# A change to a kernel

A Trainium2 kernel in Tile for eight cores. Each change is traced through the code before it is run; then its result is given, and at the end why.

## The inputs

From the reference program:

~~~python
D_MODEL = 2048
BATCH = 1
SEQ = 256
DEPTH = 2
N_EVEN = (DEPTH + 1) // 2
N_ODD = DEPTH // 2
RMS_EPS = 1e-6
HG_HEADS = 8
HG_KDIM = 128
HG_VDIM = D_MODEL // 2 // HG_HEADS
HG_CHUNK = 64
HG_K_TOTAL = HG_HEADS * HG_KDIM
HG_V_TOTAL = HG_HEADS * HG_VDIM
SB_HEADS = 8
SB_HEAD_DIM = D_MODEL // 2 // SB_HEADS
SB_BLOCK = 128
SB_TOTAL = SB_HEADS * SB_HEAD_DIM
AB_SIZES = (HG_K_TOTAL, HG_K_TOTAL, HG_V_TOTAL, HG_V_TOTAL, SB_TOTAL, SB_TOTAL, SB_TOTAL)
AB_IN_DIM = sum(AB_SIZES)
AB_SPLITS = tuple(int(v) for v in np.cumsum(AB_SIZES)[:-1])
MIX_WIDTH = HG_V_TOTAL + SB_TOTAL
POOL_WINDOWS = (2, 4, 8, 16)
N_POOL_GROUPS = len(POOL_WINDOWS)
POOL_GROUP = D_MODEL // N_POOL_GROUPS
FFN_HIDDEN = -(-8 * D_MODEL // (3 * 256)) * 256
kernel_name = 'hgrn2_stickbreak_pool_hybrid'
_drawn_inputs = setup_float32
def setup_float32(seed: int = 0) -> dict:
    key = jax.random.key(0)
    ks = jax.random.split(key, 14)
    f32 = jnp.float32
    nrm = lambda k, shape, fan_in: jax.random.normal(k, shape, f32) * (fan_in ** -0.5)
    return {
        'x': jax.random.normal(ks[0], (BATCH, SEQ, D_MODEL), f32),
        'mix_norm': 1.0 + 0.02 * jax.random.normal(ks[1], (DEPTH, D_MODEL), f32),
        'ffn_norm': 1.0 + 0.02 * jax.random.normal(ks[2], (DEPTH, D_MODEL), f32),
        'final_norm': 1.0 + 0.02 * jax.random.normal(ks[3], (D_MODEL,), f32),
        'ab_w_in': nrm(ks[4], (N_EVEN, D_MODEL, AB_IN_DIM), D_MODEL),
        'lb_logits': 0.1 * jax.random.normal(ks[5], (N_EVEN + 1, HG_K_TOTAL), f32),
        'hg_out_norm': 1.0 + 0.02 * jax.random.normal(ks[6], (N_EVEN, HG_VDIM), f32),
        'ab_w_out': nrm(ks[7], (N_EVEN, MIX_WIDTH, D_MODEL), MIX_WIDTH),
        'pool_w': nrm(ks[8], (N_ODD, N_POOL_GROUPS, POOL_GROUP, POOL_GROUP), POOL_GROUP),
        'pool_scale': 1.0 + 0.02 * jax.random.normal(ks[9], (N_ODD, D_MODEL), f32),
        'ffn_w_gate': nrm(ks[10], (DEPTH, D_MODEL, FFN_HIDDEN), D_MODEL),
        'ffn_w_up': nrm(ks[11], (DEPTH, D_MODEL, FFN_HIDDEN), D_MODEL),
        'ffn_w_down': nrm(ks[12], (DEPTH, FFN_HIDDEN, D_MODEL), FFN_HIDDEN),
    }
def setup_float32(seed=0):
    import zlib
    import numpy as np
    out = dict(_drawn_inputs(seed))
    spreads = {}
    factors = {'mix_norm': 2.741,
     'ffn_norm': 3.272,
     'final_norm': 2.939,
     'lb_logits': 8.0,
     'hg_out_norm': 6.301,
     'pool_scale': 4.78}
    for name, (base, spread) in spreads.items():
        noise = np.random.default_rng([zlib.crc32(name.encode()), seed]).standard_normal(out[name].shape)
        drawn = base * np.exp(spread * noise) if base else spread * noise
        out[name] = __import__('jax').numpy.asarray(drawn.astype(out[name].dtype))
    for name, factor in factors.items():
        out[name] = (out[name] * factor).astype(out[name].dtype)
    return out
def setup_inputs():
    return {k: jnp.asarray(v).astype(jnp.bfloat16) for k, v in setup_float32(0).items()}
~~~

## The kernel

This version passes the check below. Parts that the changes do not touch are left out, as marked.

~~~python
import numpy as np
import ml_dtypes
import concourse.bass as bass
from concourse import mybir
BF = mybir.dt.bfloat16
F32 = mybir.dt.float32
U16 = mybir.dt.uint16
ALU = mybir.AluOpType
ACT = mybir.ActivationFunctionType
AX = mybir.AxisListType
D = 2048
EPS = 1e-6
FMIN = 2.75e-5
SYNC = mybir.DependencyInfo(mybir.DependencyClass.Sync, mybir.DependencyReason.DATA)
ALL8 = ("core_a", "core_b", "hbm")
def input_shard_spec():
    return {
        "ab_w_out": (None, None, ALL8),
        "ffn_norm": (None, ALL8),
        "final_norm": (ALL8,),
        "lb_logits": (None, ALL8),
        "pool_w": (None, ("core_a", "core_b"), None, "hbm"),
# ... lines 23 to 27 left out
    }
def _constants():
    i = np.arange(128)
    ident = np.eye(128, dtype=np.float32)
    neg = np.where(i[:, None] >= i[None, :], -1e9, 0.0)
    cb = np.concatenate([ident, neg], axis=1).astype(ml_dtypes.bfloat16)
    upper = -(i[:, None] >= i[None, :]).astype(np.float32)
    cf = upper
    mask = (i[:, None] <= i[None, :]).astype(np.uint16)
    band = np.zeros((4, 128, 3, 128), np.float32)
    for g, w in enumerate((2, 4, 8, 16)):
        d = i[None, :] - i[:, None]
        inw = (d >= 0) & (d < w)
        band[g, :, 0] = inw / np.minimum(i + 1, w)[None, :] - ident
        band[g, :, 1] = inw / w - ident
        band[g, :, 2] = (d + 128 < w) / w
    return cb, cf, mask, band
def kernel(tc, ins, outs):
    nc = tc.nc
    out = outs[0]
    cb_np, cf_np, mask_np, band_np = _constants()
    cb_d = nc.inline_tensor(cb_np, name="cb_d")
    cf_d = nc.inline_tensor(cf_np, name="cf_d")
    mask_d = nc.inline_tensor(mask_np, name="mask_d")
    band_d = nc.inline_tensor(band_np, name="band_d")
    pid = nc.sync.partition_id()
    pid_v = nc.vector.partition_id()
    pid_a = nc.scalar.partition_id()
    pid_g = nc.gpsimd.partition_id()
    import contextlib
    with contextlib.ExitStack() as es:
        cp = es.enter_context(tc.sbuf_pool(name="cp", bufs=1))
        tp = es.enter_context(tc.sbuf_pool(name="tp", bufs=2))
        pp = es.enter_context(tc.psum_pool(name="pp", bufs=8))
        early_stack = es.enter_context(contextlib.ExitStack())
        ep = early_stack.enter_context(tc.sbuf_pool(name="ep", bufs=1))
        w = ep.tile([128, 16, 896], BF, name="w")
        at = early_stack.enter_context(tc.sbuf_pool(name="at", bufs=2))
        def ps(shape, dt=F32):
            return pp.tile(shape, dt, name="ps", tag="ps")
        KS = list(range(0, 16, 2)) + list(range(1, 16, 2))
        inflight = []
        def wload(out_, in_, after=(), depth=3):
            d = nc.sync.dma_start(out=out_, in_=in_)
            for o in ([inflight[-depth]] if len(inflight) >= depth else []) + list(after):
                tc.add_manual_dep(d.ins, o.ins.name,
                                  SYNC, reason="pace")
            inflight.append(d)
        x = ins["x"][0]
        cb = cp.tile([128, 256], BF, name="cb")
        nc.scalar.dma_start(out=cb[:], in_=cb_d[:, :])
        ident, negm = cb[:, 0:128], cb[:, 128:256]
        xs = [ep.tile([128, D], BF, name=f"xs{h}", tag=f"xs{h}") for h in range(2)]
        for i in range(2):
            nc.sync.dma_start(out=xs[0][:, 1024 * i:1024 * i + 1024], in_=x[0:128, 1024 * i:1024 * i + 1024])
        prm = ep.tile([16, 128], BF, name="prm")
        prm2 = ep.tile([8, 128], BF, name="prm2")
        nc.scalar.dma_start(out=prm[0:16, :], in_=ins["mix_norm"][0].rearrange("(a b) -> a b", b=128))
        nc.gpsimd.dma_start(out=prm2[0:4, :], in_=ins["ffn_norm"].rearrange("l (a b) -> (l a) b", b=128))
        nc.gpsimd.dma_start(out=prm2[4:6, :], in_=ins["lb_logits"][:, :])
        nc.gpsimd.dma_start(out=prm2[6:7, :], in_=ins["hg_out_norm"][:, :])
        nc.scalar.preload_act_table_set("natural_log_exp_and_others")
        wv = ins["ab_w_in"][0].rearrange("(k p) n -> p k n", p=128)
        for k in (0, 2, 4, 6, 8, 10, 12, 14, 15):
            e = k + (2 if k < 14 else 1)
            nc.sync.dma_start(out=w[:, k:e, :], in_=wv[:, k:e, :])
        nc.sync.dma_start(out=xs[1][:], in_=x[128:256, :])
        cf = cp.tile([128, 3, 128], F32, name="cf")
        nc.sync.dma_start(out=cf[:, 0], in_=cf_d[:, :])
        nc.gpsimd.memset(cf[:, 1], -1.0)
        nc.gpsimd.memset(cf[:, 2], 1.0)
        upper, nones, ones_f = (cf[:, i] for i in range(3))
        hmask = cp.tile([128, 128], U16, name="hmask")
        nc.sync.dma_start(out=hmask[:], in_=mask_d[:, :])
        xo = cp.tile([128, 2, 256], BF, name="xo")
        nc.sync.dma_start(out=xo[:], in_=x.rearrange("(h t) d -> t h d", h=2)[:, :, bass.ds(pid * 256, 256)])
        wo = cp.tile([128, 16, 256], BF, name="wo")
        def gu_pieces(l, tiles):
            return [(tiles[k // 2][:, k % 2, i, :], ins[n][l].rearrange("(k p) n -> p k n", p=128)[:, k, :])
                    for k in KS for i, n in enumerate(("ffn_w_gate", "ffn_w_up"))]
        def load(pieces, n, after=(), depth=4):
            for _ in range(min(n, len(pieces))):
                wload(*pieces.pop(0), after, depth=depth)
        def pack_lo(gul, k):
            nc.vector.tensor_copy(gul[1][:, k], gul[0][k // 2][:, k % 2, :, 640:704])
        def load_wd(l, t):
            v = ins["ffn_w_down"][l]
            for j in range(5):
                for n in range(0, 2048, 1024):
                    wload(t[j][:, n:n + 1024], v[128 * j:128 * j + 128, n:n + 1024], depth=4)
            for two in range(2):
                wload(t[5][64 * two:64 * two + 64, 0:1024], v[640:704, 1024 * two:1024 * two + 1024], depth=5)
            return t
        G1 = [cp.tile([128, 8, 260], BF, name=f"G1{h}") for h in range(2)]
        G2 = [cp.tile([128, 2080], BF, name=f"G2{h}") for h in range(2)]
        G4, G5, G7 = G1, G2, G1
        RS = [cp.tile([128, 2048], BF, name=f"RS{h}") for h in range(2)]
        PR = [cp.tile([128, 8, 128], BF, name=f"PR{h}") for h in range(2)]
        shared = [t[:] for t in G1 + G2 + RS + PR]
        with tc.collective(replica_groups=[list(range(8))], shared_outs=shared, sems=24) as cc:
            sems = iter(cc.sems)
            def send(dst, src):
                s = next(sems)
                n = cc.remote_dma_broadcast_einops(dst[:].bitcast(F32), src.bitcast(F32), remote_sem=s, repeat="R p f -> S p R f")
                cc.wait_inc(s, n, acquire=[dst[:]])
            def scatter(dst, src):
                s = next(sems)
                n = cc.remote_dma_broadcast_einops(dst, src, remote_sem=s, rearrange="R p S f -> S p R f")
                cc.wait_inc(s, n, acquire=[dst])
            onesb = cp.tile([128, 128], BF, name="onesb")
            nc.vector.memset(onesb[:], 1.0)
            stg = [ep.tile([128, 8, 128], BF, name=f"stg{h}") for h in range(2)]
            atts = [ep.tile([128, 128], BF, name=f"atts{h}") for h in range(2)]
            pay1 = [ep.tile([128, 256], BF, name=f"pay1{h}") for h in range(2)]
            for h in range(2):
                nc.gpsimd.memset(stg[h][:], 0.0)
                nc.gpsimd.memset(atts[h][:], 0.0)
            khats = [ep.tile([128, 8, 128], BF, name=f"khat{h}") for h in range(2)]
            for h in range(2):
                nc.gpsimd.memset(khats[h][:], 0.0)
            pf = cp.tile([128, 32], F32, name="pf")
            sc = cp.tile([128, 16], F32, name="sc")
            mx, e0, e1, sm, lb, ob, nob, xmin, epsv, mhalf = (sc[:, i:i + 1] for i in range(10))
            nc.vector.memset(epsv, EPS)
            nc.vector.memset(mhalf, -0.5)
            def params0():
                pt = ps([128, 32], BF)
                nc.tensor.transpose(pt[:, 0:16], prm[:], ident[0:16, 0:16])
                nc.vector.tensor_copy(pf[:, 0:16], pt[:, 0:16])
            def params():
                pt = ps([128, 32], BF)
                nc.tensor.transpose(pt[:, 0:7], prm2[0:7, :], ident[0:7, 0:7])
                nc.vector.tensor_copy(pf[:, 16:23], pt[:, 0:7])
                nc.vector.tensor_tensor(mx, pf[:, 20:21], pf[:, 21:22], op=ALU.max)
                nc.vector.tensor_scalar(mx, mx, -1.0, None, op0=ALU.mult)
                nc.scalar.activation(e0, pf[:, 20:21], ACT.Exp, bias=mx)
                nc.scalar.activation(e1, pf[:, 21:22], ACT.Exp, bias=mx)
                nc.vector.tensor_tensor(sm, e0, e1, op=ALU.add)
                nc.vector.reciprocal(sm, sm)
                nc.vector.tensor_tensor(lb, e0, sm, op=ALU.mult)
                nc.vector.tensor_tensor(ob, e1, sm, op=ALU.mult)
                nc.vector.tensor_scalar(nob, ob, -1.0, None, op0=ALU.mult)
                nc.vector.tensor_scalar(xmin, lb, -1.0, FMIN, op0=ALU.mult, op1=ALU.add)
                nc.vector.tensor_scalar(xmin, xmin, 1.8e-35, None, op0=ALU.max)
                nc.scalar.activation(xmin, xmin, ACT.Ln)
            hgn = pf[:, 22:23]
            def rstd_of(ssq, name):
                ms = tp.tile([128, 1], F32, name="ms" + name, tag="ms")
                nc.vector.tensor_scalar(ms[:], ssq, 1.0 / D, EPS, op0=ALU.mult, op1=ALU.add)
                r = cp.tile([128, 1], F32, name="rstd" + name)
                nc.gpsimd.tensor_tensor(r[:], ms[:], mhalf, op=ALU.pow)
                return r
            hT = [ep.tile([128, 16, 128], BF, name=f"hT{h}") for h in range(2)]
            def rstd_x(h):
                sq = tp.tile([128, 2], F32, name="sqx")
                junk = tp.tile([128, 1024], BF, name="junk", tag="st")
                junk2 = tp.tile([128, 1024], BF, name="junk2", tag="act")
# ... lines 185 to 188 left out
                ss = tp.tile([128, 1], F32, name="ssx")
                nc.vector.tensor_tensor(ss[:], sq[:, 0:1], sq[:, 1:2], op=ALU.add)
                r = tp.tile([128, 1], F32, name="rx")
# ... lines 192 to 200 left out
                def by_dve(c0, q):
                    nc.vector.tensor_tensor(hT[h][:, q:q + 3, :], pt[c0][:, q - c0:q - c0 + 3, :],
                                            pf[:, q:q + 3].unsqueeze(2).to_broadcast([128, 3, 128]), op=ALU.mult)
# ... lines 204 to 211 left out
            Rx = [ep.tile([128, 1, 128], F32, name=f"Rx{h}") for h in range(2)]
            def norm_x(h):
                r = yield from rstd_x(h)
                dg = tp.tile([128, 128], F32, name="dg")
                nc.vector.tensor_scalar(dg[:], ident, r[:], None, op0=ALU.mult)
                yield
                pr = ps([128, 128])
                nc.tensor.matmul(pr[:], ones_f, dg[:], start=True, stop=True)
                nc.vector.tensor_copy(Rx[h][:, 0, :], pr[:])
            def warm(n):
                p = ps([128, 512])
                for _ in range(n):
                    nc.tensor.matmul(p[:, 0:128], onesb[:], onesb[:], start=True, stop=True)
# ... lines 225 to 241 left out
            def proj(h):
                pj = [ps([128, 4, 128]) for _ in range(2)]
                for k in range(16):
                    for j in range(7):
                        nc.tensor.matmul(pj[j // 4][:, j % 4, :], w[:, k, 128 * j:128 * j + 128], hT[h][:, k, :],
                                         start=k == 0 and j % 4 == 0, stop=k == 15 and j in (3, 6), skip_group_check=True)
                        if j == 3 or j == 6:
                            yield
                done = evac_all(h, pj)
                scatter(PR[h][:], stg[h][:])
                for d in done:
                    tc.add_manual_dep(cc.triggers[-1].ins, d.ins.name, SYNC, reason="both engines' slots")
            rslot_v = {s: nc.vector.snap((pid_v + 8 * s) // 7) for s in (1, 4, 5)}
            rslot_g = {s: nc.gpsimd.snap((pid_g + 8 * s) // 7) for s in (0, 2, 3, 6)}
            kkg = [ep.tile([128, 128], F32, name=f"kk{h}") for h in range(2)]
            gc = [ep.tile([128, 128], F32, name=f"gc{h}") for h in range(2)]
            iv = [ep.tile([128, 2, 128], BF, name=f"iv{h}") for h in range(2)]
            kbs = [ep.tile([128, 128], BF, name=f"kbs{h}") for h in range(2)]
            def flat(t):
                return t[:].rearrange("p r f -> p (r f)")
            def section(h, s, slots):
                return PR[h][:, bass.ds(slots[s], 1), :]
            def attention(h, side=iter(())):
                n = h + 1
                x3 = at.tile([128, 3, 128], BF, name="x3")
                qk = at.tile([128, 128], BF, name="qk")
                vt = at.tile([128, 2, 128], BF, name="vt")
                R = Rx[h]
# ... lines 270 to 273 left out
                for i, s in ((1, 0), (2, 3)):
                    nc.gpsimd.tensor_tensor(x3[:, i:i + 1, :], section(h, s, rslot_g), R[:], op=ALU.mult)
                nc.gpsimd.tensor_tensor(vt[:, 0:1, :], section(h, 2, rslot_g), R[:], op=ALU.mult)
                nc.gpsimd.tensor_tensor(vt[:, 1:2, :], section(h, 6, rslot_g), R[:], op=ALU.mult)
                sg = at.tile([128, 3, 128], F32, name="sg3")
                def sigmoid(i, step):
                    f, kw = ((ACT.Exp, dict(scale=-1.0)), (ACT.Ln, dict(bias=1.0)), (ACT.Exp, dict(scale=-1.0)))[step]
                    nc.scalar.activation(sg[:, i], (sg if step else x3)[:, i], f, **kw)
                sigmoid(0, 0)
                l1 = at.tile([128, 2, 128], F32, name="l1")
                nc.scalar.activation(l1[:, 0], sg[:, 0], ACT.Ln, scale=lb, bias=1.0)
                nc.scalar.activation(l1[:, 1], sg[:, 0], ACT.Ln, bias=1.0)
                nc.scalar.activation(sg[:, 0], l1[:, 1], ACT.Exp, scale=-1.0)
                pz = ps([128, 2, 128])
                for b in range(n):
                    nc.tensor.matmul(pz[:, b, :], kbs[b][:], qk[:], start=b == 0, stop=False)
                    if b == h:
                        nc.tensor.matmul(pz[:, b, :], ident, negm, start=False, stop=True)
                nc.vector.tensor_scalar(x3[:, 1:3, :], x3[:, 1:3, :], -80.0, None, op0=ALU.max)
                next(side, None)
                za = at.tile([128, 2, 128], F32, name="za")
                sigmoid(1, 0)
                nc.scalar.activation(za[:, 0:n], pz[:, 0:n], ACT.Abs)
                g = gc[h]
                nc.vector.tensor_tensor_scan(g[:], l1[:, 0], l1[:, 1], 0.0, op0=ALU.add, op1=ALU.subtract)
                yield
                pv = ps([128, 2, 128], BF)
                for i in range(2):
                    nc.tensor.transpose(pv[:, i, :], vt[:, i, :], ident)
                g3 = g[:].rearrange("p (b s) -> p b s", s=16)
                gm = at.tile([128, 8, 16], F32, name="gm")
                nc.vector.tensor_tensor(gm[:], g3, g3[:, :, 7:8].to_broadcast([128, 8, 16]), op=ALU.subtract)
                db = at.tile([128, 8, 8], F32, name="db")
                nc.vector.tensor_tensor(db[:], g3[:, :, 7:8].to_broadcast([128, 8, 8]),
                                        g3[:, :, 7].unsqueeze(1).to_broadcast([128, 8, 8]), op=ALU.subtract)
                kk = kkg[h]
                nc.vector.tensor_scalar(kk[:], sg[:, 0, :], nob, ob, op0=ALU.mult, op1=ALU.add)
                nc.vector.tensor_scalar(db[:], db[:], 0.0, None, op0=ALU.min)
                ek = at.tile([128, 128], F32, name="ek")
                nc.scalar.activation(ek[:], gm[:].rearrange("p b s -> p (b s)"), ACT.Exp, scale=-1.0)
                nc.vector.tensor_tensor(ek[:], ek[:], kk[:], op=ALU.mult)
                nc.vector.tensor_copy(iv[h][:], pv[:])
# ... lines 316 to 320 left out
                eq = at.tile([128, 128], F32, name="eq")
                nc.scalar.activation(eq[:], gm[:].rearrange("p b s -> p (b s)"), ACT.Exp)
                if h == 1:
                    eb = at.tile([128, 128], F32, name="eb", bufs=1)
# ... lines 325 to 327 left out
                def make_khat(*ids):
                    for i in ids:
                        e = nc.gpsimd if i < 5 else nc.vector
                        m = i + 1
                        e.tensor_tensor(khat[:, i, 0:16 * m].rearrange("p (b s) -> p b s", s=16), e3[:, 0:m],
                                        db[:, i, 0:m].unsqueeze(2).to_broadcast([128, m, 16]), op=ALU.mult)
                make_khat(0, 7, 1, 6, 2)
                spl = at.tile([128, 2, 128], F32, name="spl")
                nc.vector.scalar_tensor_tensor(spl[:, 0:n], pz[:, 0:n], 0.0, za[:, 0:n], op0=ALU.max, op1=ALU.add)
                make_khat(3, 4)
                qs = at.tile([128, 128], F32, name="qs")
                nc.vector.tensor_tensor(qs[:], sg[:, 1, :], x3[:, 1, :], op=ALU.mult)
                make_khat(5)
                qh = at.tile([128, 128], BF, name="qh")
                nc.vector.tensor_tensor(qh[:], eq[:], qs[:], op=ALU.mult)
                next(side, None)
                if h == 1:
                    qi = at.tile([128, 128], BF, name="qi", bufs=1)
# ... lines 346 to 351 left out
                wt = at.tile([128, 2, 128], BF, name="wt")
# ... lines 353 to 359 left out
                if h == 1:
                    pb = ps([128, 128])
                    nc.tensor.matmul(pb[:], ka[0][:], qi[:], start=True, stop=True)
                    ab = at.tile([128, 128], BF, name="ab", bufs=1)
# ... lines 364 to 376 left out
                sq = at.tile([128, 128], BF, name="sqo", bufs=1)
                nc.scalar.activation(sq[:], po[:], ACT.Square)
                gs = at.tile([128, 128], F32, name="gs", bufs=1)
                nc.vector.scalar_tensor_tensor(gs[:], x3[:, 2, :], hgn, sg[:, 2, :], op0=ALU.mult, op1=ALU.mult)
                og = at.tile([128, 128], F32, name="og", bufs=1)
# ... lines 382 to 385 left out
                lr = at.tile([128, 128], F32, name="lr", bufs=1)
# ... lines 387 to 390 left out
                if h == 0:
                    ea = at.tile([128, 128], F32, name="ea", bufs=1)
                    nc.scalar.activation(ea[:], gc[0][:], ACT.Exp, scale=-1.0, bias=gc[0][:, 127:128])
                    nc.vector.tensor_tensor(ka[0][:], ea[:], kkg[0][:], op=ALU.mult)
            ka = [ep.tile([128, 128], BF, name="ka")]
            x1T = [cp.tile([128, 2, 128], BF, name=f"x1T{h}") for h in range(2)]
            def dmajor(mm, xT, gcol, G, pre=None):
                sq = tp.tile([128, 2, 128], BF, name="sqd")
                pay = tp.tile([128, 260], BF, name="pay")
                px = [ps([128, 128]) for _ in range(2)]
                if pre:
                    for m in range(2):
                        pre(px[m][:], m)
                    yield
                for m in range(2):
                    mm(px[m][:], m)
                    if m == 1:
                        nc.scalar.activation(sq[:, m], px[m][:], ACT.Square)
                    d = nc.vector.tensor_scalar(pay[:, 128 * m:128 * m + 128], px[m][:], pf[:, gcol + m:gcol + m + 1], None, op0=ALU.mult)
                    if m == 0:
                        marks["pay"] = d
                        send(G[:, 0:1024].rearrange("p (r f) -> p r f", r=8), pay[:, 0:128])
                        nc.scalar.activation(sq[:, m], px[m][:], ACT.Square)
                    yield
                pss = ps([128, 2])
                for m in range(2):
                    nc.tensor.matmul(pss[:, m:m + 1], sq[:, m, :], onesb[:, 0:1], start=True, stop=True)
                nc.vector.tensor_copy(pay[:, 256:260].bitcast(F32), pss[:])
                send(G[:, 1024:2080].rearrange("p (r f) -> p r f", r=8), pay[:, 128:260])
                for m in range(2):
                    nc.scalar.copy(xT[:, m], px[m][:])
            def gathered_rstd(G, name):
                ss = tp.tile([128, 1], F32, name="ssg")
                sums = (G[:].bitcast(F32)[:, :, 128:130] if len(G.shape) == 3 else
                        G[:, 1024:2080].bitcast(F32).rearrange("p (r f) -> p r f", r=8)[:, :, 64:66])
                nc.vector.tensor_reduce(ss[:], sums, axis=AX.XY, op=ALU.add)
                return rstd_of(ss[:], name)
            def outproj(h):
                def half(p, m, a):
                    for r in range(8):
                        nc.tensor.matmul(p, wo[:, 8 * a + r, 128 * m:128 * m + 128], flat(G1[h])[:, 1024 - 1024 * a + 128 * r:1152 - 1024 * a + 128 * r],
                                         start=False, stop=(r == 7 and a == 0))
                def pre(p, m):
                    nc.tensor.matmul(p, xo[:, h, 128 * m:128 * m + 128], ident, start=True, stop=False)
                    half(p, m, 1)
                yield from dmajor(lambda p, m: half(p, m, 0), x1T[h], 16, G2[h], pre)
            def ffn(l, h, G, gul, wd, stream=False):
                gu, lo = gul
                dg = tp.tile([128, 128], F32, name="dg")
                def rstd():
                    rs = gathered_rstd(G, f"f{l}{h}")
                    nc.vector.tensor_scalar(dg[:], ident, rs[:], None, op0=ALU.mult)
                if not stream:
                    rstd()
                R = cp.tile([128, 1, 128], F32, name=f"R{l}{h}", tag=f"R{h}")
                act = tp.tile([128, 6, 128], BF, name="act")
                banks = {}
                def evac_gu(j):
                    pg_ = banks.pop(j)
                    t = tp.tile([128, 2, 128], BF, name="gut")
                    sg = tp.tile([128, 128], BF, name="sg")
                    if j < 5:
                        nc.vector.tensor_tensor(t[:], pg_, R[:].to_broadcast([128, 2, 128]), op=ALU.mult)
                        nc.scalar.activation(sg[:], t[:, 0, :], ACT.Silu)
                        nc.vector.tensor_tensor(act[:, j, :], sg[:], t[:, 1, :], op=ALU.mult)
                    else:
                        nc.vector.tensor_tensor(t[:, 0, :], pg_[:, 0, :], R[:, 0, :], op=ALU.mult)
                        nc.scalar.activation(sg[64:128, :], t[0:64, 0, :], ACT.Silu)
                        nc.vector.tensor_tensor(act[64:128, j, :], sg[64:128, :], t[64:128, 0, :], op=ALU.mult)
                        nc.vector.tensor_tensor(act[0:64, j, :], sg[64:128, :], t[64:128, 0, :], op=ALU.mult)
                def gu_mm(p, j, k, **kw):
                    rhs = G[:, 1024 + 132 * (k // 2):1152 + 132 * (k // 2)] if k % 2 else G[:, 64 * k:64 * k + 128]
                    if j == 10:
                        nc.tensor.matmul(p, lo[:, k].rearrange("p a b -> p (a b)"), rhs, **kw)
                    else:
                        nc.tensor.matmul(p, gu[k // 2][:, k % 2, j % 2, 128 * (j // 2):128 * (j // 2) + 128], rhs, **kw)
                def make_R():
                    pr = ps([128, 128])
                    nc.tensor.matmul(pr[:], ones_f, dg[:], start=True, stop=True)
                    nc.vector.tensor_copy(R[:, 0, :], pr[:])
                if stream:
# ... lines 472 to 486 left out
                    for b in range(3):
                        hi = min(4 * b + 4, 11)
                        for j in range(4 * b, hi):
                            for k in last if j < 10 else KS[12:]:
                                gu_mm(pb[b][:, j % 4, :], j, k, start=False, stop=k == last[1] and j == hi - 1, skip_group_check=True)
                        yield
                        for u in range(2 * b, (hi + 1) // 2):
                            banks[u] = pb[b][:, 2 * u % 4:min(2 * u % 4 + 2, hi - 4 * b), :]
                            evac_gu(u)
                else:
                    for n, j in enumerate((0, 1, 2, 5, 3, 4)):
                        pg_ = ps([128, 2, 128])
                        banks[j] = pg_[:]
                        for i in range(2 if j < 5 else 1):
                            for k in KS:
                                gu_mm(pg_[:, i, :], 2 * j + i, k, start=k == 0, stop=k == 15)
                            if n == 1 and i == 0:
                                make_R()
                                evac_gu(0)
                            if (i == 1 or j == 5) and n:
                                evac_gu(j)
                            yield
                st = tp.tile([128, 2048], BF, name="st")
                pd = [ps([128, 512]) for n in range(4)]
                def leftover():
                    for n in (0, 2, 1, 3):
                        lo_p = 64 * (n // 2)
                        nc.tensor.matmul(pd[n][:], act[lo_p:lo_p + 64, 5, :], wd[5][lo_p:lo_p + 64, 512 * (n % 2):512 * (n % 2) + 512], start=not stream, stop=stream)
                if stream:
                    for j in range(5):
                        for n in range(4):
                            nc.tensor.matmul(pd[n][:], act[:, j, :], wd[j][:, 512 * n:512 * n + 512], start=j == 0, stop=False)
                        yield
                if not stream:
                    leftover()
                if not stream:
                    for n in range(2):
                        for j in range(4):
                            nc.tensor.matmul(pd[n][:], act[:, j, :], wd[j][:, 512 * n:512 * n + 512], start=False, stop=False)
                        yield
                else:
                    leftover()
                for n in range(4):
                    for j in range(4 if n < 2 else 0, 0 if stream else 5):
                        nc.tensor.matmul(pd[n][:], act[:, j, :], wd[j][:, 512 * n:512 * n + 512], start=False, stop=j == 4)
                    if n % 2:
                        nc.scalar.copy(st[:, 512 * n:512 * n + 512], pd[n][:])
                    else:
                        nc.vector.tensor_copy(st[:, 512 * n:512 * n + 512], pd[n][:])
                    if n:
                        yield
                scatter(RS[h][:].rearrange("p (r f) -> p r f", r=8), st[:].rearrange("p (r f) -> p r f", r=8))
            def reduced(h, xT, grow, G, keep):
                px = [ps([128, 128]) for m in range(2)]
                for m in range(2):
                    nc.tensor.matmul(px[m][:], xT[:, m, :], ident, start=True, stop=False)
                rv = RS[h][:].rearrange("p (r f) -> p r f", r=8)
                s4 = tp.tile([128, 4, 256], BF, name="s4")
                nc.vector.tensor_tensor(s4[:, 0:2], rv[:, 0:2], rv[:, 2:4], op=ALU.add)
                if keep is not None:
                    nc.vector.tensor_tensor(s4[:, 2:4], rv[:, 4:6], rv[:, 6:8], op=ALU.add)
                    terms = [s4[:, r] for r in range(4)]
                else:
                    terms = [rv[:, r] for r in range(4, 8)] + [s4[:, r] for r in range(2)]
                yield
                for r, t in enumerate(terms):
                    for m in range(2):
                        nc.tensor.matmul(px[m][:], ident, t[:, 128 * m:128 * m + 128], start=False, stop=r == len(terms) - 1)
                pay = tp.tile([128, 260], BF, name="payt")
                j2 = tp.tile([128, 256], BF, name="j2")
                for m in range(2):
                    nc.scalar.activation(j2[:, 128 * m:128 * m + 128], px[m][:], ACT.Square, accum_out=pay[:, 256 + 2 * m:258 + 2 * m].bitcast(F32))
                    nc.vector.tensor_tensor(pay[:, 128 - 128 * m:256 - 128 * m], px[1 - m][:], grow[:, 128 - 128 * m:256 - 128 * m], op=ALU.mult)
                send(G, pay[:])
                if keep is not None:
                    for m in range(2):
                        nc.scalar.copy(keep[:, 128 * m:128 * m + 128], px[m][:])
            def run(gen):
                for _ in gen:
                    pass
            def weave(main, side, at_):
                at_ = list(at_)
                for u, _ in enumerate(main):
                    while at_ and at_[0] <= u + 1:
                        at_.pop(0)
                        next(side, None)
                run(side)
            ET = mybir.EngineType
            engines = {ET.PE, ET.DVE, ET.Activation, ET.Pool}
            def script(order, **gens):
                for c in order:
                    next(gens[c], None)
# ... lines 579 to 592 left out
            gu0 = [cp.tile([128, 2, 2, 704], BF, name=f"gu0{c}", tag=f"gu0{c}") for c in range(8)]
            gup = gu_pieces(0, gu0)
            gu0 = gu0, cp.tile([128, 16, 2, 64], BF, name="gul0", tag="gul")
            load(gup, 9)
            tx, n1 = transpose_x(1), norm_x(1)
            next(tx)
            a0, p1 = attention(0, tx), proj(1)
            script("pppppppp" "a" "pp" "a" "pppppppp" "a" "a" "n" "p" "a" "a" "pp" "a", a=a0, p=p1, n=n1)
            run(a0)
            load(gup, 2, [marks["lr"]])
            next(n1)
            run(p1)
            load(gup, 1, [marks["evac"]])
            o0 = outproj(0)
            next(o0)
            next(n1)
            warm(8)
            next(o0)
            load(gup, 32, [marks["pay"]])
            next(o0)
            run(n1)
            run(o0)
            wd0 = []
            a1, f0 = attention(1), ffn(0, 0, G2[0], gu0, wd0, stream=True)
            script("a" "f" "a" "fff" "a" "f" "a" "f" "a" "a" "f" "a", a=a1, f=f0)
            run(a1)
# ... lines 619 to 621 left out
            wd0 += load_wd(0, [lp.tile([128, 2048 if j < 5 else 1024], BF, name=f"wd0{j}") for j in range(6)])
            band = cp.tile([128, 3, 128], F32, name="band")
            wload(band[:], band_d[bass.ds(pid // 2, 1), :, :, :].rearrange("o p a b -> p (o a) b"), depth=6)
            pw = cp.tile([128, 4, 256], BF, name="pw")
            wload(pw[:], ins["pool_w"][0, 0].rearrange("(c p) n -> p c n", p=128), depth=6)
            prow = cp.tile([128, 3, 256], BF, name="prow")
            wload(prow[:, 0, :], ins["mix_norm"][1:2, bass.ds(pid * 256, 256)].partition_broadcast(128), depth=6)
            wload(prow[:, 1, :], ins["pool_scale"][0:1, :].partition_broadcast(128), depth=6)
            wload(prow[:, 2, :], ins["final_norm"].rearrange("(a b) -> a b", a=1).partition_broadcast(128), depth=6)
            gu1 = [lp.tile([128, 2, 2, 704], BF, name=f"gu1{c}") for c in range(8)]
            load(gu_pieces(1, gu1), 32, depth=5)
            gu1 = gu1, cp.tile([128, 16, 2, 64], BF, name="gul1", tag="gul")
            x2 = [cp.tile([128, 256], BF, name=f"x2{h}") for h in range(2)]
            x3T = [cp.tile([128, 2, 128], BF, name=f"x3T{h}") for h in range(2)]
            xg = [cp.tile([128, 2, 256], BF, name=f"xg{h}") for h in range(2)]
            rs4 = [None, None]
            def poolmix(h):
                yield from reduced(h, x1T[h], prow[:, 0, :], G4[h], x2[h])
                yield
                rs4[h] = gathered_rstd(G4[h], f"p{h}")
                nc.vector.tensor_copy(xg[h][:], G4[h][:, bass.ds((pid_v // 2) * 2, 2), 0:256])
                bs = tp.tile([128, 2, 128], BF, name="bs")
                nc.vector.tensor_scalar(bs[:, 0, :], band[:, h, :], rs4[h][:], None, op0=ALU.mult)
                if h == 1:
                    nc.vector.tensor_scalar(bs[:, 1, :], band[:, 2, :], rs4[0][:], None, op0=ALU.mult)
                yield
                pq_ = ps([128, 4, 128])
                for c in range(4):
                    sl = slice(128 * (c % 2), 128 * (c % 2) + 128)
                    nc.tensor.matmul(pq_[:, c, :], xg[h][:, c // 2, sl], bs[:, 0, :], start=True, stop=h == 0)
                    if h == 1:
                        nc.tensor.matmul(pq_[:, c, :], xg[0][:, c // 2, sl], bs[:, 1, :], start=False, stop=True)
                pl = tp.tile([128, 4, 128], BF, name="pl")
                nc.vector.tensor_copy(pl[:, 0:2], pq_[:, 0:2])
                nc.scalar.copy(pl[:, 2:4], pq_[:, 2:4])
                yield
                def mm(p, m):
                    nc.tensor.matmul(p, x2[h][:, 128 * m:128 * m + 128], ident, start=True, stop=False)
                    for c in range(4):
                        nc.tensor.matmul(p, pw[:, c, 128 * m:128 * m + 128], pl[:, c, :], start=False, stop=c == 3)
                yield from dmajor(mm, x3T[h], 18, G5[h])
            def finish(h):
                yield from reduced(h, x3T[h], prow[:, 2, :], G7[h], None)
                yield
                ot = tp.tile([128, 8, 256], BF, name="ot", tag="st")
                ov = out[0, 128 * h:128 * h + 128, :].rearrange("p (a b) -> p a b", a=8)
                if h == 0:
                    rs = gathered_rstd(G7[h], f"o{h}")
                    nc.vector.tensor_scalar(ot[:], G7[h][:, :, 0:256], rs[:], None, op0=ALU.mult)
                    nc.sync.dma_start(out=ov, in_=ot[:])
                else:
                    ss = tp.tile([128, 1], F32, name="ssg")
                    nc.vector.tensor_reduce(ss[:], G7[h][:].bitcast(F32)[:, :, 128:130], axis=AX.XY, op=ALU.add)
                    rs = tp.tile([128, 1], F32, name="rx")
                    nc.scalar.activation(rs[:], ss[:], ACT.Ln, scale=1.0 / D, bias=epsv)
                    nc.scalar.activation(rs[:], rs[:], ACT.Exp, scale=-0.5)
                    for q in range(0, 8, 4):
                        nc.vector.tensor_scalar(ot[:, q:q + 3], G7[h][:, q:q + 3, 0:256], rs[:], None, op0=ALU.mult)
                        nc.scalar.activation(ot[:, q + 3], G7[h][:, q + 3, 0:256], ACT.Copy, scale=rs[:])
                        (nc.scalar if q else nc.sync).dma_start(out=ov[:, q:q + 4], in_=ot[:, q:q + 4])
            o1 = outproj(1)
            script("foffoofo", f=f0, o=o1)
            run(f0)
            nc.vector.tensor_tensor(pw[:], pw[:], prow[:, 1:2, :].to_broadcast([128, 4, 256]), op=ALU.mult)
            weave(ffn(0, 1, G2[1], gu0, wd0), poolmix(0), (3, 5, 8, 10, 11, 11, 12))
            wd1 = load_wd(1, [cp.tile([128, 2048 if j < 5 else 1024], BF, name=f"wd1{j}", tag=f"gu0{j}") for j in range(6)])
            weave(ffn(1, 0, G5[0], gu1, wd1, stream=True), poolmix(1), (5, 6, 11, 13, 14, 14, 16))
            weave(ffn(1, 1, G5[1], gu1, wd1), finish(0), (3, 5, 9))
            tc.keep_in_program_order(nc.scalar.preload_act_table_set("natural_log_exp_and_others"))
            f1 = finish(1)
            next(f1)
            warm(24)
            run(f1)
~~~

## The check

Each version is built for the chip and then run in the instruction-level simulator with its race detector on. The run must end, and the outputs must be finite and agree with the reference within bounds. A version can fail by a data race, a semaphore race, a deadlock, NaN or inf, wrong values, a read of memory that it has not written, or a refusal by the build. The simulator fills memory that was never written with NaN and refuses most reads of bytes that still belong to an earlier tile. Tile gives a tile its slot at its first write; tiles of one tag take their slots in the order in which the code first writes them, while other ready work may be reordered; a deadlock over slots is found when the kernel is built.

## Change 1, to the kernel above

~~~diff
--- before.py
+++ after.py
@@ -31,9 +31,6 @@
     ident = np.eye(128, dtype=np.float32)
     neg = np.where(i[:, None] >= i[None, :], -1e9, 0.0)
     cb = np.concatenate([ident, neg], axis=1).astype(ml_dtypes.bfloat16)
-    upper = -(i[:, None] >= i[None, :]).astype(np.float32)
-    cf = upper
-    mask = (i[:, None] <= i[None, :]).astype(np.uint16)
     band = np.zeros((4, 128, 3, 128), np.float32)
     for g, w in enumerate((2, 4, 8, 16)):
         d = i[None, :] - i[:, None]
@@ -41,14 +38,12 @@
         band[g, :, 0] = inw / np.minimum(i + 1, w)[None, :] - ident
         band[g, :, 1] = inw / w - ident
         band[g, :, 2] = (d + 128 < w) / w
-    return cb, cf, mask, band
+    return cb, band
 def kernel(tc, ins, outs):
     nc = tc.nc
     out = outs[0]
-    cb_np, cf_np, mask_np, band_np = _constants()
+    cb_np, band_np = _constants()
     cb_d = nc.inline_tensor(cb_np, name="cb_d")
-    cf_d = nc.inline_tensor(cf_np, name="cf_d")
-    mask_d = nc.inline_tensor(mask_np, name="mask_d")
     band_d = nc.inline_tensor(band_np, name="band_d")
     pid = nc.sync.partition_id()
     pid_v = nc.vector.partition_id()
@@ -93,14 +88,12 @@
             nc.sync.dma_start(out=w[:, k:e, :], in_=wv[:, k:e, :])
         nc.sync.dma_start(out=xs[1][:], in_=x[128:256, :])
         cf = cp.tile([128, 3, 128], F32, name="cf")
-        nc.sync.dma_start(out=cf[:, 0], in_=cf_d[:, :])
+        nc.gpsimd.tensor_scalar(cf[:, 0], negm, -1.0, None, op0=ALU.max)
         nc.gpsimd.memset(cf[:, 1], -1.0)
         nc.gpsimd.memset(cf[:, 2], 1.0)
         upper, nones, ones_f = (cf[:, i] for i in range(3))
         hmask = cp.tile([128, 128], U16, name="hmask")
-        nc.sync.dma_start(out=hmask[:], in_=mask_d[:, :])
         xo = cp.tile([128, 2, 256], BF, name="xo")
-        nc.sync.dma_start(out=xo[:], in_=x.rearrange("(h t) d -> t h d", h=2)[:, :, bass.ds(pid * 256, 256)])
         wo = cp.tile([128, 16, 256], BF, name="wo")
         def gu_pieces(l, tiles):
             return [(tiles[k // 2][:, k % 2, i, :], ins[n][l].rearrange("(k p) n -> p k n", p=128)[:, k, :])
@@ -155,6 +148,7 @@
                 nc.tensor.transpose(pt[:, 0:16], prm[:], ident[0:16, 0:16])
                 nc.vector.tensor_copy(pf[:, 0:16], pt[:, 0:16])
             def params():
+                nc.vector.scalar_tensor_tensor(hmask[:], negm, 0.0, ident, op0=ALU.is_ge, op1=ALU.add)
                 pt = ps([128, 32], BF)
                 nc.tensor.transpose(pt[:, 0:7], prm2[0:7, :], ident[0:7, 0:7])
                 nc.vector.tensor_copy(pf[:, 16:23], pt[:, 0:7])
@@ -291,6 +285,7 @@
                         nc.tensor.matmul(pz[:, b, :], ident, negm, start=False, stop=True)
                 nc.vector.tensor_scalar(x3[:, 1:3, :], x3[:, 1:3, :], -80.0, None, op0=ALU.max)
                 next(side, None)
+                nc.gpsimd.tensor_copy(xo[:, h:h + 1, :], xs[h][:].rearrange("p (r f) -> p r f", r=8)[:, bass.ds(pid_g, 1), :])
                 za = at.tile([128, 2, 128], F32, name="za")
                 sigmoid(1, 0)
                 nc.scalar.activation(za[:, 0:n], pz[:, 0:n], ACT.Abs)
@@ -434,7 +429,7 @@
                     nc.tensor.matmul(p, xo[:, h, 128 * m:128 * m + 128], ident, start=True, stop=False)
                     half(p, m, 1)
                 yield from dmajor(lambda p, m: half(p, m, 0), x1T[h], 16, G2[h], pre)
-            def ffn(l, h, G, gul, wd, stream=False):
+            def ffn(l, h, G, gul, wd, stream=False, split=False):
                 gu, lo = gul
                 dg = tp.tile([128, 128], F32, name="dg")
                 def rstd():
@@ -508,34 +503,49 @@
                             yield
                 st = tp.tile([128, 2048], BF, name="st")
                 pd = [ps([128, 512]) for n in range(4)]
+                def wdn(j, n):
+                    p0, p1 = (0, 128) if j < 5 else (64 * (n % 2), 64 * (n % 2) + 64) if split else (64 * (n // 2), 64 * (n // 2) + 64)
+                    if split:
+                        v = wd[j][p0:p1].rearrange("p (r m f) -> p r m f", m=2, f=128)
+                        return v[:, 4 * (n % 2) if j < 5 else 0:4 * (n % 2) + 4 if j < 5 else 4, n // 2]
+                    c = 512 * (n if j < 5 else n % 2)
+                    return wd[j][p0:p1, c:c + 512]
                 def leftover():
-                    for n in (0, 2, 1, 3):
-                        lo_p = 64 * (n // 2)
-                        nc.tensor.matmul(pd[n][:], act[lo_p:lo_p + 64, 5, :], wd[5][lo_p:lo_p + 64, 512 * (n % 2):512 * (n % 2) + 512], start=not stream, stop=stream)
+                    for n in ((0, 1, 2, 3) if split else (0, 2, 1, 3)):
+                        lo_p = 64 * (n % 2) if split else 64 * (n // 2)
+                        nc.tensor.matmul(pd[n][:], act[lo_p:lo_p + 64, 5, :], wdn(5, n), start=not stream, stop=stream)
                 if stream:
                     for j in range(5):
                         for n in range(4):
-                            nc.tensor.matmul(pd[n][:], act[:, j, :], wd[j][:, 512 * n:512 * n + 512], start=j == 0, stop=False)
+                            nc.tensor.matmul(pd[n][:], act[:, j, :], wdn(j, n), start=j == 0, stop=False)
                         yield
                 if not stream:
                     leftover()
                 if not stream:
                     for n in range(2):
                         for j in range(4):
-                            nc.tensor.matmul(pd[n][:], act[:, j, :], wd[j][:, 512 * n:512 * n + 512], start=False, stop=False)
+                            nc.tensor.matmul(pd[n][:], act[:, j, :], wdn(j, n), start=False, stop=False)
                         yield
                 else:
                     leftover()
                 for n in range(4):
                     for j in range(4 if n < 2 else 0, 0 if stream else 5):
-                        nc.tensor.matmul(pd[n][:], act[:, j, :], wd[j][:, 512 * n:512 * n + 512], start=False, stop=j == 4)
-                    if n % 2:
+                        nc.tensor.matmul(pd[n][:], act[:, j, :], wdn(j, n), start=False, stop=j == 4)
+                    if split and n == 3:
+                        c1 = nc.vector.tensor_copy(st[:, 1536:1792], pd[n][:, 0:256])
+                        c2 = nc.scalar.copy(st[:, 1792:2048], pd[n][:, 256:512])
+                        tc.declare_no_dep(c2.ins, c1.ins, reason="both only read the bank")
+                    elif n % 2:
                         nc.scalar.copy(st[:, 512 * n:512 * n + 512], pd[n][:])
                     else:
                         nc.vector.tensor_copy(st[:, 512 * n:512 * n + 512], pd[n][:])
+                    if split and n % 2:
+                        sl = slice(512 * n - 512, 512 * n + 512)
+                        scatter(RS[h][:, sl].rearrange("p (r f) -> p r f", r=8), st[:, sl].rearrange("p (r f) -> p r f", r=8))
                     if n:
                         yield
-                scatter(RS[h][:].rearrange("p (r f) -> p r f", r=8), st[:].rearrange("p (r f) -> p r f", r=8))
+                if not split:
+                    scatter(RS[h][:].rearrange("p (r f) -> p r f", r=8), st[:].rearrange("p (r f) -> p r f", r=8))
             def reduced(h, xT, grow, G, keep):
                 px = [ps([128, 128]) for m in range(2)]
                 for m in range(2):
@@ -608,7 +618,7 @@
             next(n1)
             warm(8)
             next(o0)
-            load(gup, 32, [marks["pay"]])
+            load(gup, 32, [marks["pay"]], depth=5)
             next(o0)
             run(n1)
             run(o0)
@@ -665,20 +675,43 @@
                 yield
                 ot = tp.tile([128, 8, 256], BF, name="ot", tag="st")
                 ov = out[0, 128 * h:128 * h + 128, :].rearrange("p (a b) -> p a b", a=8)
-                if h == 0:
-                    rs = gathered_rstd(G7[h], f"o{h}")
-                    nc.vector.tensor_scalar(ot[:], G7[h][:, :, 0:256], rs[:], None, op0=ALU.mult)
-                    nc.sync.dma_start(out=ov, in_=ot[:])
-                else:
-                    ss = tp.tile([128, 1], F32, name="ssg")
-                    nc.vector.tensor_reduce(ss[:], G7[h][:].bitcast(F32)[:, :, 128:130], axis=AX.XY, op=ALU.add)
-                    rs = tp.tile([128, 1], F32, name="rx")
-                    nc.scalar.activation(rs[:], ss[:], ACT.Ln, scale=1.0 / D, bias=epsv)
-                    nc.scalar.activation(rs[:], rs[:], ACT.Exp, scale=-0.5)
-                    for q in range(0, 8, 4):
-                        nc.vector.tensor_scalar(ot[:, q:q + 3], G7[h][:, q:q + 3, 0:256], rs[:], None, op0=ALU.mult)
-                        nc.scalar.activation(ot[:, q + 3], G7[h][:, q + 3, 0:256], ACT.Copy, scale=rs[:])
-                        (nc.scalar if q else nc.sync).dma_start(out=ov[:, q:q + 4], in_=ot[:, q:q + 4])
+                rs = gathered_rstd(G7[h], f"o{h}")
+                nc.vector.tensor_scalar(ot[:], G7[h][:, :, 0:256], rs[:], None, op0=ALU.mult)
+                nc.sync.dma_start(out=ov, in_=ot[:])
+            def finish_split(h):
+                pay = tp.tile([128, 260], BF, name="payt")
+                j2 = tp.tile([128, 256], BF, name="j2")
+                G = flat(G7[h])
+                px = [ps([128, 128]) for m in range(2)]
+                for m in range(2):
+                    nc.tensor.matmul(px[m][:], x3T[h][:, m, :], ident, start=True, stop=False)
+                for m in range(2):
+                    cols = slice(128 * m, 128 * m + 128)
+                    rv = RS[h][:, 1024 * m:1024 * m + 1024].rearrange("p (r f) -> p r f", r=8)
+                    s2 = tp.tile([128, 2, 128], BF, name="s2")
+                    nc.vector.tensor_tensor(s2[:], rv[:, 0:2], rv[:, 2:4], op=ALU.add)
+                    terms = [rv[:, r] for r in range(4, 8)] + [s2[:, r] for r in range(2)]
+                    for r, t in enumerate(terms):
+                        nc.tensor.matmul(px[m][:], ident, t, start=False, stop=r == 5)
+                    nc.scalar.activation(j2[:, cols], px[m][:], ACT.Square, accum_out=pay[:, 256 + 2 * m:258 + 2 * m].bitcast(F32))
+                    nc.vector.tensor_tensor(pay[:, cols], px[m][:], prow[:, 2, cols], op=ALU.mult)
+                    if m == 0:
+                        send(G[:, 0:1024].rearrange("p (r f) -> p r f", r=8), pay[:, 0:128])
+                        yield
+                send(G[:, 1024:2080].rearrange("p (r f) -> p r f", r=8), pay[:, 128:260])
+                ot = tp.tile([128, 8, 256], BF, name="ot", tag="st")
+                ov = out[0, 128 * h:128 * h + 128, :].rearrange("p (a b) -> p a b", a=8)
+                g0 = G[:, 0:1024].rearrange("p (r f) -> p r f", r=8)
+                g1 = G[:, 1024:2080].rearrange("p (r f) -> p r f", r=8)
+                ss = tp.tile([128, 1], F32, name="ssg")
+                nc.vector.tensor_reduce(ss[:], G[:, 1024:2080].bitcast(F32).rearrange("p (r f) -> p r f", r=8)[:, :, 64:66], axis=AX.XY, op=ALU.add)
+                rs = tp.tile([128, 1], F32, name="rx")
+                nc.scalar.activation(rs[:], ss[:], ACT.Ln, scale=1.0 / D, bias=epsv)
+                nc.scalar.activation(rs[:], rs[:], ACT.Exp, scale=-0.5)
+                for q in range(0, 8, 4):
+                    nc.vector.tensor_scalar(ot[:, q:q + 4, 0:128], g0[:, q:q + 4], rs[:], None, op0=ALU.mult)
+                    nc.vector.tensor_scalar(ot[:, q:q + 4, 128:256], g1[:, q:q + 4, 0:128], rs[:], None, op0=ALU.mult)
+                    nc.sync.dma_start(out=ov[:, q:q + 4], in_=ot[:, q:q + 4])
             o1 = outproj(1)
             script("foffoofo", f=f0, o=o1)
             run(f0)
@@ -686,9 +719,9 @@
             weave(ffn(0, 1, G2[1], gu0, wd0), poolmix(0), (3, 5, 8, 10, 11, 11, 12))
             wd1 = load_wd(1, [cp.tile([128, 2048 if j < 5 else 1024], BF, name=f"wd1{j}", tag=f"gu0{j}") for j in range(6)])
             weave(ffn(1, 0, G5[0], gu1, wd1, stream=True), poolmix(1), (5, 6, 11, 13, 14, 14, 16))
-            weave(ffn(1, 1, G5[1], gu1, wd1), finish(0), (3, 5, 9))
+            weave(ffn(1, 1, G5[1], gu1, wd1, split=True), finish(0), (3, 5, 9))
             tc.keep_in_program_order(nc.scalar.preload_act_table_set("natural_log_exp_and_others"))
-            f1 = finish(1)
+            f1 = finish_split(1)
             next(f1)
-            warm(24)
+            warm(20)
             run(f1)
~~~

### Trace

1. Hunks, in order.
 - `_constants`: drops `upper`, `cf`, `mask`.
 - Head of `kernel`: drops `cf_d`, `mask_d`.
 - Loads: `cf[:, 0]` now comes from a GpSimd `tensor_scalar`; the DMAs into `hmask` and `xo` go.
 - `params`: a VectorE instruction writes `hmask`.
 - `attention`: a GpSimd copy writes `xo[:, h]` from `xs[h]`.
 - `ffn`: a `split` flag; the down product reads `wdn(j, n)`; bank `pd[3]` is evacuated by two engines with `declare_no_dep`; two scatters replace one.
 - `load(gup, 32, ...)`: depth 4 becomes 5.
 - `finish`: keeps only its h=0 branch; `finish_split` is new, with tag `s2`, two sends into `G7[1]`, and `ot` on tag `st`.
 - Tail: `split=True`, `finish_split(1)`, `warm(20)`.

2. `nc.gpsimd.tensor_scalar(cf[:, 0], negm, -1.0, None, op0=ALU.max)`. `negm` is -1e9 for i>=j and 0 elsewhere, so the max gives -1 and 0, which is `-(i >= j)`. Both operands are in SBUF, where GpSimd may work. `cb` is written by `nc.scalar.dma_start(out=cb[:]...)` earlier, and Tile orders that read. The neighbouring memsets touch `cf[:, 1]` and `cf[:, 2]`. Same values, so this closes.

3. `hmask`: (`negm` >= 0) is 1 for i<j, and adding `ident` puts 1 on the diagonal. That equals `i <= j`, with integers 0 and 1 in U16. Is it written before it is read? `params` also writes `lb`, which `attention` reads in `ACT.Ln, scale=lb`, so its call must precede attention; the calling line is left out. Both inputs start at partition 0, so the different-quadrant hazard of VectorE does not arise.

4. `xo[:, h:h + 1, :]` takes `xs[h]` viewed as eight 256-column blocks at `bass.ds(pid_g, 1)`; both sides are [128,1,256]. The old DMA put `x[128h+t, pid*256:...]` at `xo[t, h]`, which are the same bytes. `pid_g` is GpSimd's own register value. For h=0, `run(a0)` precedes `next(o0)`; for h=1, `run(a1)` precedes `script("foffoofo", ...)`. `xs` lies in `ep`, and `attention` uses other `ep` tiles such as `kbs`, so it is live then. Whether left-out `rstd_x` or `transpose_x` writes `xs` in place cannot be read; the printed names `junk` and `hT` suggest separate outputs.

5. Depth 5 pacing: piece i waits for piece i-5 in place of i-4. Both edges point backward on the Sync queue, so no cycle appears, and Tile still orders each piece's bytes before its readers.

6. `wdn` with split, j<5: `wd[j]` [128,2048] becomes r=8, m=2, f=128. n=0 takes r 0..3, m=0; n=1 takes r 4..7, m=0; n=2 takes r 0..3, m=1; n=3 takes r 4..7, m=1. Each is [128,4,128], 512 columns for one bank. For j=5, `load_wd` puts columns 0:1024 on partitions 0..63 and 1024:2048 on 64..127. n=1 uses partitions 64..127, r 0..3, m=0, which are global blocks 4..7; `lo_p = 64 * (n % 2)` matches. Row tiles alternate 0, 64, 0, 64 into four separate banks, so two row tiles do not share a bank. Without split the slices are the old ones. The rhs is 3-D against a 2-D output with equal counts; no printed line bears on a refusal of that.

7. Accumulation: `leftover` starts each `pd[n]` with `start=True`; j=0..3 then accumulate for n=0 and 1, and the final loop adds j=4; n=2 and 3 add j=0..4. Each of the four banks gets one start and one stop at j=4.

8. Scatters: after n=1, `st[:, 0:1024]` holds r=0..7, f=128 for m=0; after n=3, columns 1024:2048 hold m=1. The destination slices of `RS[1]` match `rv = RS[h][:, 1024 * m:1024 * m + 1024]`. Later evacuations write other columns of `st`. Could a peer overwrite `RS[1]` while it is being read? A scatter needs `G5[1]` from all cores, and each core sends that after its `reduced` consumed `RS[1]`. That closes it.

9. Semaphores: `sems=24`. Printed calls after the change: PR 2, outproj 4, ffn 5, poolmix 2+4, finish 1, finish_split 2, which makes 20. The sends into `G1` are left out; two per half give 24 exactly, and the old count would be 22. The printed lines show no excess.

10. `finish_split`: `px[0]` and `px[1]` are separate banks, each started with x3T and stopped at r=5. The terms are rv[4..7] and two pair sums, eight blocks in all. The squares go to `pay[:, 256:258]` and `258:260`; the second send carries 128:260, so as F32 the sums sit at 64:66, as the reduction reads. `G[:, 0:1024]` and `1024:2080` are 8×128 and 8×132. The last use of `G1[1]` was `poolmix(1)`, whose G5 sends precede any peer's ffn(1,1) product. The output takes 128 columns from `g0` and 128 from `g1`, the right order.

11. Slots: finish(0) ends at its third advance, u+1=9, before `st` of ffn(1,1) is first written. `ot` of half 1 then waits for the first `ot`'s DMA, which waits for nothing later. PSUM after ffn holds two `px` and one warm bank. `s2` adds 1 KiB per partition.

12. Now the two evacuations of `pd[3]`: `c1 = nc.vector.tensor_copy(st[:, 1536:1792], pd[n][:, 0:256])`, `c2 = nc.scalar.copy(st[:, 1792:2048], pd[n][:, 256:512])`, `tc.declare_no_dep(c2.ins, c1.ins, ...)`. Does anything else order them? Both wait on the same last matmul, j=4, n=3. c1's queue predecessor on VectorE is the n=2 copy and c2's on ScalarE is the n=1 copy; neither chains one to the other. The scatter comes after both. So the pair is free to overlap, over all 128 partitions of one 2 KiB bank.

13. Is read against read harmless, as the reason string says? The values written to `st` are disjoint. But the Trainium skill's page PSUM — Partial Sum Buffer states that any two of TensorE, ScalarE and VectorE on one bank and quadrant at once raise `PSUM_COLLISION`, a ScalarE read with a VectorE read included, even at disjoint columns, and that colliding reads return wrong data. Tile normally serialises such a pair, and this line removes that edge. The stated reason does not hold on the chip; whether the detector counts two reads is not printed.

14. Weighing: every other new access closed, apart from the left-out lines. The one open fault is the unordered ScalarE and VectorE access to the bank of `pd[3]`. It arises on each core once, when both engines become ready after the same matmul. The forecast is a PSUM bank conflict reported as a race; the doubt is whether the check counts read with read.

Verdict before the run: it fails with a data race (chance of passing: 46 in 100).

### Result

The version failed with a data race.

~~~text
concourse.bass_interp.WorkerRaceCondition: Worker process crashed during simulation: 1 (exit code 1), 2 (exit code 1), 5 (exit code 1), 6 (exit code 1), 7 (exit code 1), 8 (exit code 1)
Worker 1 raised bass_rust.PsumBankConflict: PSUM bank conflict (core 0): DVE READ(ps_2264) and the earlier Activation READ(ps_2264) both use PSUM bank 7, partitions 0-31, and nothing orders them: the earlier instruction is Activation instruction #130 and engine DVE is only synchronized with Activation instructions through #128. Two engines may not access one 2048-byte PSUM bank within the same 32-partition quadrant at the same time, reads included and whether or not their bytes overlap (here partitions 0-127 on Activation and 0-127 on DVE): the bank is one single-ported RAM per partition and t [cut]
Prior Instruction I-2295 : ACT TensorCopy wait:S[PE_88]>=1286 out=[dt.bfloat16@st_2260_set+1792:[[2048, 128], [1, 256]]] in=[dt.float32@ps_2264_set+256:[[512, 128], [1, 256]]]  update:S[Activation_88]++1 layer=timed_kernel
Current Instruction I-2294 : DVE TensorCopy wait:S[PE_88]>=1286 out=[dt.bfloat16@st_2260_set+1536:[[2048, 128], [1, 256]]] in=[dt.float32@ps_2264_set:[[512, 128], [1, 256]]]  update:S[DVE_88]++1 layer=timed_kernel
Prior Instruction Traceback:
File "kernel.py", line 722, in kernel
weave(ffn(1, 1, G5[1], gu1, wd1, split=True), finish(0), (3, 5, 9))
File "kernel.py", line 579, in weave
for u, _ in enumerate(main):
File "kernel.py", line 536, in ffn
c2 = nc.scalar.copy(st[:, 1792:2048],
~~~

## Trying a fix

Steps 12 and 13 found this fault. I-2294 is `c1`, the DVE read of `ps_2264`; I-2295 is `c2`, the Activation read at +256. Both wait only for PE at 1286 and share bank 7. `declare_no_dep` removed their ordering, so a repair must restore it; dropping that line does.

~~~diff
--- before.py
+++ after.py
@@ -533,7 +533,6 @@
                         nc.tensor.matmul(pd[n][:], act[:, j, :], wdn(j, n), start=False, stop=j == 4)
                     if split and n == 3:
-                        c1 = nc.vector.tensor_copy(st[:, 1536:1792], pd[n][:, 0:256])
-                        c2 = nc.scalar.copy(st[:, 1792:2048], pd[n][:, 256:512])
-                        tc.declare_no_dep(c2.ins, c1.ins, reason="both only read the bank")
+                        nc.vector.tensor_copy(st[:, 1536:1792], pd[n][:, 0:256])
+                        nc.scalar.copy(st[:, 1792:2048], pd[n][:, 256:512])
                     elif n % 2:
                         nc.scalar.copy(st[:, 512 * n:512 * n + 512], pd[n][:])
~~~

Without the declaration, Tile serialises the two engines on the bank of `pd[3]`, and the scatter still waits for both halves of `st`. No tile, semaphore or byte is added, and no wait cycle arises, since neither copy needs the scatter. The risk is a second fault behind the first, in `finish_split`, its two sends or the left-out lines; the trace's accounting of slots, columns and 24 semaphores makes that the smaller chance. Chance of passing: 85 in 100.

The patched version passed the check.

The run confirms that ordering the two readers of `pd[3]` satisfies the check (not run on a chip). Tile now serialises them, which cures the fault; the overlap of the two copies is given up, and the rest of the change stays. "a repair must restore it" is too strong: separate banks for the halves would also do. The forecast's "24 semaphores" rests on step 9's guess at left-out lines.

## Why change 1 failed

The rule that decides the case stands in the message and on the Trainium skill's PSUM page: two engines may not use one bank within a quadrant at once, reads and disjoint bytes included. Before the change each `pd[n]` was evacuated by one engine. On trn2 the collision of a ScalarE read with a VectorE read is measured and mostly returns wrong data, so on a chip the output would be at risk when the copies overlap (not run).

The trace in hindsight. The forecast was right. Steps 12 and 13 decided it, and the result settles the doubt of step 13, "whether the detector counts two reads": it does.

Step 9 counts 20 printed calls (2+4+5+2+4+1+2). Its "two per half give 24" is a guess at left-out lines, as is the in-place doubt of step 4; step 3 leans on an unseen call to `params`. The patched version keeps those lines and passed, so they did not fail there.

To carry over. When a change splits one PSUM tile's evacuation between ScalarE and VectorE and waives the dependency, check bank and quadrant rather than bytes or read-versus-write: two engines' reads of one bank and quadrant need an order, or must go to separate banks or quadrants.
